# A change to a kernel

A Trainium2 kernel in Tile for eight cores. Each change is traced through the code before it is run; then its result is given, and at the end why.

## The inputs

From the reference program:

~~~python
D_MODEL = 1024
BATCH = 1
SEQ = 1024
DEPTH = 1
D_CONV = D_MODEL // 2
CONV_WIDTH = 31
M_INNER = D_MODEL // 2
M_HEADS = 4
M_HEAD_DIM = M_INNER // M_HEADS
QK_CONV_WIDTH = 4
CHUNK = 64
N_GROUPS = 4
E_PER_GROUP = 8
N_EXPERTS = N_GROUPS * E_PER_GROUP
TOP_K = 2
D_EXPERT = D_MODEL // 2
EXPERT_ROWS = 128
RMS_EPS = 1e-6
LN_EPS = 1e-5
IN_WIDTHS = (D_CONV, D_CONV, M_INNER, M_INNER, M_INNER, M_INNER, M_HEADS, M_HEADS, D_MODEL, D_MODEL)
D_IN = 2 * D_CONV + 4 * M_INNER + 2 * M_HEADS + 2 * D_MODEL
kernel_name = "hybrid_conformer_mlstm_hmoe_adaln"
_drawn_inputs = setup_float32
def setup_float32(seed: int = 0) -> dict:
    key = jax.random.key(0)
    ks = jax.random.split(key, 32)
    L, D = DEPTH, D_MODEL
    def nrm(k, shape, scale):
        return jax.random.normal(k, shape, jnp.float32) * scale
    b_if = jnp.concatenate([
        nrm(ks[6], (L, M_HEADS), 0.1),
        jnp.linspace(3.0, 6.0, M_HEADS, dtype=jnp.float32)[None, :] + nrm(ks[7], (L, M_HEADS), 0.1)], axis=-1)
    return {
        "x": nrm(ks[0], (BATCH, SEQ, D), 1.0),
        "c": nrm(ks[1], (BATCH, D), 1.0),
        "w_ada": nrm(ks[2], (L, D, 6 * D), 0.5 * D ** -0.5),
        "b_ada": nrm(ks[3], (L, 6 * D), 0.02),
        "g_norm1": 1.0 + nrm(ks[4], (L, D), 0.02),
        "w_in": nrm(ks[5], (L, D, D_IN), D ** -0.5),
        "b_if": b_if,
        "conv_dw_w": nrm(ks[8], (L, CONV_WIDTH, D_CONV), CONV_WIDTH ** -0.5),
        "conv_dw_b": nrm(ks[9], (L, D_CONV), 0.02),
        "conv_ln_g": 1.0 + nrm(ks[10], (L, D_CONV), 0.02),
        "conv_ln_b": nrm(ks[11], (L, D_CONV), 0.02),
        "w_conv_out": nrm(ks[12], (L, D_CONV, D), D_CONV ** -0.5),
        "qk_conv_w": nrm(ks[13], (L, QK_CONV_WIDTH, 2 * M_INNER), QK_CONV_WIDTH ** -0.5),
        "qk_conv_b": nrm(ks[14], (L, 2 * M_INNER), 0.02),
        "m_norm_g": 1.0 + nrm(ks[15], (L, M_INNER), 0.02),
        "w_m_out": nrm(ks[16], (L, M_INNER, D), M_INNER ** -0.5),
        "w_out": nrm(ks[17], (L, D, D), D ** -0.5),
        "g_norm2": 1.0 + nrm(ks[18], (L, D), 0.02),
        "w_rg": nrm(ks[19], (L, D, N_GROUPS), D ** -0.5),
        "b_rg": nrm(ks[20], (L, N_GROUPS), 0.01),
        "w_re": nrm(ks[21], (L, D, N_EXPERTS), D ** -0.5),
        "b_re": nrm(ks[22], (L, N_EXPERTS), 0.01),
        "w_e_gate": nrm(ks[23], (L, N_EXPERTS, D, D_EXPERT), D ** -0.5),
        "w_e_up": nrm(ks[24], (L, N_EXPERTS, D, D_EXPERT), D ** -0.5),
        "w_e_down": nrm(ks[25], (L, N_EXPERTS, D_EXPERT, D), D_EXPERT ** -0.5),
        "g_final": 1.0 + nrm(ks[26], (D,), 0.02),
    }
def setup_float32(seed=0):
    import zlib
    import numpy as np
    out = dict(_drawn_inputs(seed))
    spreads = {}
    factors = {'b_ada': 2.913,
     'g_norm1': 8.0,
     'conv_dw_b': 8.0,
     'conv_ln_g': 8.0,
     'conv_ln_b': 8.0,
     'qk_conv_b': 8.0,
     'm_norm_g': 8.0,
     'g_norm2': 5.55,
     'b_rg': 8.0,
     'b_re': 8.0,
     'g_final': 2.8}
    for name, (base, spread) in spreads.items():
        noise = np.random.default_rng([zlib.crc32(name.encode()), seed]).standard_normal(out[name].shape)
        drawn = base * np.exp(spread * noise) if base else spread * noise
        out[name] = __import__('jax').numpy.asarray(drawn.astype(out[name].dtype))
    for name, factor in factors.items():
        out[name] = (out[name] * factor).astype(out[name].dtype)
    return out
def setup_inputs():
    return {k: jnp.asarray(v).astype(jnp.bfloat16) for k, v in setup_float32(0).items()}
~~~

## The kernel

This version passes the check below. Parts that the changes do not touch are left out, as marked.

~~~python
import numpy as np
import concourse.bass as bass
from concourse import mybir
from concourse.libnrt import get_dma_mask_from_physical, logical_to_physical_core_id, PhysicalAddress
RG = [list(range(8))]
NEG = -1.0e30
def input_shard_spec():
    return {}
def _const_table():
    t = np.zeros((128, 384), np.float32)
    p = np.arange(128)
    t[:, 0:128] = np.eye(128)
    t[:, 128:256] = (p[:, None] <= p[None, :])
    t[:, 256:384] = (p[:, None] < p[None, :])
    return t
def _core_table():
    t = np.zeros((8, 128, 784), np.float32)
    p = np.arange(128)
    for c in range(8):
        par, head = c & 1, c >> 1
        t[c, :, 0] = (1 - par) * 128.0 ** -0.5
        t[c, :, 1] = par * 128.0 ** -0.5
# ... lines 23 to 32 left out
def kernel(tc, ins, outs):
    nc = tc.nc
    bf, f32, f16, fr = (mybir.dt.bfloat16, mybir.dt.float32, mybir.dt.float16, mybir.dt.float32r)
    i32, u32 = mybir.dt.int32, mybir.dt.uint32
    AF, OP, AX = mybir.ActivationFunctionType, mybir.AluOpType, mybir.AxisListType
    V, S, G, T = nc.vector, nc.scalar, nc.gpsimd, nc.tensor
    ds = bass.ds
    ctab = nc.inline_tensor(_const_table(), name="ctab")
    ptab = nc.inline_tensor(_core_table(), name="ptab")
    pid = nc.sync.partition_id()
    head = (pid >> 1).with_bounds(min_val=0, max_val=3)
    x, w_in = ins["x"], ins["w_in"]
    def bcast(ap, n):
        return ap.unsqueeze(len(ap.shape)).to_broadcast(list(ap.shape) + [n])
    def exch(o, i, pat, kind, **kw):
        with tc.collective(replica_groups=RG, shared_outs=[o], sems=1) as cc:
            (r,) = cc.sems
            inc = cc.remote_dma_broadcast_einops(o, i, remote_sem=r, **{kind: pat}, **kw)
            return cc.wait_inc(r, inc, acquire=[o])
    with (
        tc.sbuf_pool(name="keep", bufs=1) as K,
        tc.psum_pool(name="ps", bufs=8) as PS,
        tc.tile_pool(name="dr", bufs=1, space=bass.MemoryType.DRAM) as DR,
    ):
        def ps(shape, dt, name):
            return PS.tile(shape, dt, name=name, tag="b")
        def warm(src, n):
            pw_ = ps([128, 512], f32, "pw_")
            for _ in range(n):
                T.matmul(pw_[:], idb[:], src, start=True, stop=True)
        F_ = tc.sbuf_pool(name="pf", bufs=1, side="right")
        PF = F_.__enter__()
        A = tc.sbuf_pool(name="pa", bufs=1)
        PA = A.__enter__()
        X_ = tc.sbuf_pool(name="px", bufs=1)
        PX = X_.__enter__()
        pidg = nc.gpsimd.partition_id()
        headg = (pidg >> 1).with_bounds(min_val=0, max_val=3)
        rowsA = PA.tile([64, 128], bf, name="rowsA")
        rowsB = PA.tile([64, 128], bf, name="rowsB")
        V.memset(rowsB[:], 0.0)
        def ld(dst, src, eng=None):
            return (eng or nc.sync).dma_start(out=dst, in_=src)
        r128 = lambda ap: ap.rearrange("(k p) -> k p", p=128)
        ct = K.tile([128, 384], f32, name="ct")
        wsrc = ins["w_ada"][0].rearrange("(k p) c -> p k c", p=128)
        wada1 = PX.tile([128, 8, 256], bf, name="wada1")
        ld(rowsA[0:8, :], r128(ins["c"][0]))
        ld(ct[:], ctab[:, :], nc.scalar)
        ld(wada1[:], wsrc[:, :, ds(pid * 256, 256)])
        wr = PX.tile([128, 8, 840], bf, name="wr")
        wada2 = PX.tile([128, 8, 512], bf, name="wada2")
        def ldw(o, n, c0, eng):
            return ld(wr[:, :, o:o + n], w_in[0][:, ds(c0, n)].rearrange("(k p) c -> p k c", p=128), eng)
        pts = K.tile([128, 12], f32, name="pts")
        ldw(384, 128, 2048 + head * 128, nc.sync)
        ld(rowsA[8:16, :], r128(ins["g_norm1"][0]), nc.scalar)
        ld(rowsA[16:64, :], r128(ins["b_ada"][0]), nc.scalar)
        ld(pts[:], ptab[:, :, 0:12][ds(pid, 1)].rearrange("o p f -> (o p) f"))
        ldw(512, 256, 3080 + pid * 256, nc.sync)
        ldw(768, 64, 2560 + pid * 64, nc.sync)
        ld(wr[:, :, 832:840], w_in[0][:, 3072:3080].rearrange("(k p) c -> p k c", p=128), nc.scalar)
        xts, xld = [], []
        for j in range(8):
            xt = PX.tile([128, 1024], bf, name="xt", bufs=7)
            xld.append(ld(xt[:], x[0][128 * j:128 * j + 128, :], nc.sync))
            xts.append(xt)
        qb = ins["qk_conv_b"][0].rearrange("(o c) -> o c", o=1)
# ... lines 101 to 108 left out
        ld(rowsB[18:22, :], ins["qk_conv_w"][0][:, ds(headg * 128 + 512, 128)], nc.gpsimd)
        ldw(256, 64, pid * 64, nc.sync)
        ldw(320, 64, 512 + pid * 64, nc.sync)
        ldw(0, 128, 1024 + head * 128, nc.sync)
        ldw(128, 128, 1536 + head * 128, nc.sync)
        late = ld(wada2[:], wsrc[:, :, ds(pid * 512 + 2048, 512)])
        pt = PA.tile([128, 784], f32, name="pt")
        ld(pt[:, 12:784], ptab[:, :, 12:784][ds(pid, 1)].rearrange("o p f -> (o p) f"))
        dww = PA.tile([128, 64], bf, name="dww")
        V.memset(dww[:], 0.0)
        ld(dww[0:31, :], ins["conv_dw_w"][0][:, ds(pid * 64, 64)])
        bdw = PA.tile([128, 64], bf, name="bdw")
        V.memset(bdw[:], 0.0)
        ld(bdw[0:1, :], ins["conv_dw_b"][0].rearrange("(o c) -> o c", o=1)[:, ds(pid * 64, 64)])
        bif8 = PA.tile([128, 8], bf, name="bif8")
        ld(bif8[:], ins["b_if"][0:1, :].to_broadcast([128, 8]))
        brt = PA.tile([128, 36], bf, name="brt")
        ld(brt[:, 0:4], ins["b_rg"][0:1, :].to_broadcast([128, 4]))
        ld(brt[:, 4:36], ins["b_re"][0:1, :].to_broadcast([128, 32]))
        xo = K.tile([128, 1024], bf, name="xo")
        ld(xo[:], x[0][ds(pid * 128, 128), :])
        wrt_b = PA.tile([128, 8, 36], bf, name="wrt_b")
        ld(wrt_b[:, :, 0:4], ins["w_rg"][0].rearrange("(k p) c -> p k c", p=128))
        ld(wrt_b[:, :, 4:36], ins["w_re"][0].rearrange("(k p) c -> p k c", p=128))
        wts = []
        def load_expert(pool, e, offs=None):
            out, dmas = [], []
            for q, (nm, key, kt, n) in enumerate((("wg", "w_e_gate", 8, 512), ("wu", "w_e_up", 8, 512), ("wd", "w_e_down", 4, 1024))):
                kw = {} if offs is None else {"offset": offs + 8192 * q}
                t = pool.tile([128, kt, n], bf, name=f"{nm}{e}", **kw)
                src = ins[key][0][ds(pid + 8 * e, 1)].rearrange("o (k p) f -> p (o k) f", p=128)
                for h in range(2):
                    sl = slice(h * kt // 2, (h + 1) * kt // 2)
                    dmas.append((t[:, sl, :], src[:, sl, :]))
                out.append(t)
            wts.append(out)
            return dmas
        def fill(pieces, behind=None):
            ds_ = [ld(*p) for p in pieces]
            if behind is not None:
                after(ds_, behind)
        def after(insts, name):
            for q in insts:
                tc.add_manual_dep(q.ins, name.ins.name, mybir.DependencyInfo(mybir.DependencyClass.Sync, mybir.DependencyReason.DATA), reason="order of loads")
        def follow(i, o):
            tc.add_manual_dep(i.ins, o.ins.name, mybir.DependencyInfo(mybir.DependencyClass.NoSync, mybir.DependencyReason.DATA), reason="order on the engine")
        wout = PF.tile([128, 8, 1024], fr, name="wout", offset=0)
# ... lines 156 to 158 left out
        ybufs = [DR.tile([1024, 512], bf, name=f"ybuf{h}") for h in range(2)]
        zt = PA.tile([128, 64], bf, name="zt")
# ... lines 161 to 164 left out
        idb = K.tile([128, 128], bf, name="idb")
        V.tensor_copy(idb[:], idf)
        nhf = K.tile([128, 8], f32, name="nhf")
        V.memset(nhf[:], -0.5)
        def rsq(out, ms, n=1):
            G.tensor_tensor(out, ms, nhf[:, 0:n], op=OP.pow)
        cols = K.tile([128, 128], f32, name="cols")
        prc = ps([128, 8], bf, "prc")
        T.transpose(prc[:], rowsA[0:8, :], idb[0:8, 0:8])
        cc8 = PA.tile([128, 8], f32, name="cc8")
        V.tensor_copy(cc8[:], prc[:])
        sc = PA.tile([128, 8], f32, name="sc")
        th = PA.tile([128, 8], f32, name="th")
        S.activation(th[:], cc8[:], AF.Tanh, scale=0.5)
        V.tensor_scalar(th[:], th[:], 1.0, 0.5, op0=OP.add, op1=OP.mult)
        V.tensor_tensor(sc[:], th[:], cc8[:], op=OP.mult)
        cs = PA.tile([128, 8, 2], f16, name="cs")
        V.tensor_copy(cs[:, :, 0], sc[:])
        V.tensor_tensor(cs[:, :, 1], sc[:], cs[:, :, 0], op=OP.subtract)
        def matvec(w, n, name):
# ... lines 185 to 188 left out
            snd = K.tile([128, n], f32, name="ms" + name)
            mt = PA.tile([128, n, 2], f32, name="mt" + name)
# ... lines 191 to 194 left out
            rcv = K.tile([128, 8, n], f32, name="mr" + name)
# ... lines 196 to 201 left out
        ss = PA.tile([128, 8], f32, name="ss")
        rstd = PA.tile([128, 8], f32, name="rstd")
        junk = PX.tile([128, 1024], bf, name="junk")
        xT = PX.tile([128, 8, 1024], fr, name="xT")
        xord, sq0 = [], []
        def x_tile(j):
            px = ps([128, 8, 128], bf, "px")
            for k in range(8):
                T.transpose(px[:, k, :], xts[j][:, 128 * k:128 * k + 128], idb[:])
            i = (V.tensor_copy if j > 1 else S.copy)(xT[:, :, 128 * j:128 * j + 128], px[:])
            xord.append(i)
            if j > 1:
                follow(i, scaled)
            i = S.activation(junk[:], xts[j][:], AF.Square, accum_out=ss[:, j:j + 1])
            if j:
                follow(i, xord[1])
            else:
                sq0.append(i)
        def rstd_half(h):
            c = slice(4 * h, 4 * h + 4)
            i = G.tensor_scalar(rstd[:, c], ss[:, c], 1.0 / 1024, 1e-6, op0=OP.mult, op1=OP.add)
            tc.add_manual_dep(i.ins, mwait.ins.name, mybir.DependencyInfo(mybir.DependencyClass.NoSync, mybir.DependencyReason.DATA), reason="after the exchange")
            rsq(rstd[:, c], rstd[:, c], 4)
        rbc = PX.tile([128, 1024], f32, name="rbc")
        def rbc_half(h):
            p1 = ps([128, 512], f32, "p1")
            for j4 in range(4):
                j = 4 * h + j4
                T.matmul(p1[:, 128 * j4:128 * j4 + 128], rstd[:, j:j + 1].to_broadcast([128, 128]), idf, start=True, stop=True)
            S.copy(rbc[:, 512 * h:512 * h + 512], p1[:])
        mod = K.tile([128, 48], f32, name="mod")
        V.tensor_tensor(mod[:, 0:16], mr1[:].rearrange("p r f -> p (r f)"), cols[:, 16:32], op=OP.add)
        a1 = K.tile([128, 8], f32, name="a1")
        V.scalar_tensor_tensor(a1[:], mod[:, 8:16], 1.0, cols[:, 8:16], op0=OP.add, op1=OP.mult)
        sh16 = K.tile([128, 8], f16, name="sh16")
        V.tensor_copy(sh16[:], mod[:, 0:8])
        wc = PX.tile([128, 8, 384], fr, name="wc")
        wt = PX.tile([128, 8, 452], fr, name="wt")
        for k in range(8):
            scaled = V.tensor_scalar(wt[:, k, 0:448], wr[:, k, 384:832], a1[:, k:k + 1], None, op0=OP.mult)
        ifm = PA.tile([128, 8, 2, 4], f32, name="ifm")
        V.tensor_tensor(ifm[:], wr[:, :, 832:840].rearrange("p k (a b) -> p k a b", a=2),
                        pts[:, 4:12].rearrange("p (a b) -> p a b", a=2).unsqueeze(1).to_broadcast([128, 8, 2, 4]), op=OP.mult)
        ifs = PA.tile([128, 8, 2], f32, name="ifs")
        V.tensor_reduce(ifs[:], ifm[:], axis=AX.X, op=OP.add)
        ifb = PA.tile([128, 8, 2], bf, name="ifb")
# ... lines 248 to 251 left out
        sht = PX.tile([128, 452], f32, name="sht")
        vt = PA.tile([128, 8, 130], fr, name="vt")
        cst = PA.tile([128, 2], f32, name="cst")
# ... lines 255 to 257 left out
        gsend = PA.tile([128, 8, 320], f16, name="gsend")
        ift = PA.tile([128, 8, 4], f32, name="ift")
        def setup_columns():
# ... lines 261 to 267 left out
            shc = PA.tile([128, 4], f32, name="shc")
            V.tensor_copy(shc[:, 0:3], psh[:, 0:3])
            V.tensor_scalar(shc[:, 3:4], shc[:, 2:3], 0.5, None, op0=OP.mult)
            nsh = PA.tile([128, 2], f32, name="nsh")
            V.tensor_scalar(nsh[:], shc[:, 0:2], -1.0, None, op0=OP.mult)
            qkb = PA.tile([128, 2], f32, name="qkb")
# ... lines 274 to 277 left out
            dw2 = PA.tile([32, 128], bf, name="dw2")
            i = V.tensor_copy(dw2[:].rearrange("p (d c) -> p d c", d=2), dww[0:32, :].unsqueeze(1).to_broadcast([32, 2, 64]))
            follow(i, xord[7])
            T.matmul(pw[:], dw2[:], idb[0:32, 0:32], start=True, stop=True)
            wl = PA.tile([128, 32], f32, name="wl")
            V.tensor_scalar(wl[:], pw[:], 0.5, None, op0=OP.mult)
            wp = PA.tile([128, 16], f32, name="wp")
# ... lines 285 to 287 left out
            D = PA.tile([128, 16, 64], f16, name="D")
# ... lines 289 to 291 left out
            for g in range(2):
                dq = PA.tile([128, 4, 128], f16, name=f"dq{g}")
# ... lines 294 to 297 left out
        x_tile(1)
        follow(sq0[0], xord[1])
        pt_ = ps([128, 450], f32, "pt_")
        for k in range(8):
# ... lines 302 to 309 left out
        for j in range(8):
# ... lines 311 to 316 left out
            if j >= 2 and j % 2 == 0:
                for k in range((j - 2) // 2 * 3, min(8, (j - 2) // 2 * 3 + 3)):
                    S.activation(wc[:, k, :], wr[:, k, 0:384], AF.Copy, scale=a1[:, k:k + 1])
            if j == 5:
                sc_ = setup_columns()
# ... lines 322 to 326 left out
            zj = PX.tile([128, 452], f32, name="zj", bufs=2)
            V.scalar_tensor_tensor(zj[:], pz[:], rstd[:, j:j + 1], sht[:], op0=OP.mult, op1=OP.add)
            S.activation(gsend[:, j, :], zj[:, 128:448], AF.Tanh, scale=0.5)
            S.copy(vt[:, j, 0:128], zj[:, 0:128])
            G.tensor_copy(ift[:, j, :], zj[:, 448:452])
        shc, nsh, qkb, D, dqs = (sc_[k] for k in ("shc", "nsh", "qkb", "D", "dqs"))
        U = PA.tile([128, 1064], f16, name="U")
        V.memset(U[:, 0:33], 0.0)
        for h in range(2):
            hs = slice(512 * h, 512 * h + 512)
            pz = ps([128, 512], f32, "pz")
            for k in range(8):
                T.matmul(pz[:], wc[:, k, 256:384], xT[:, k, hs], start=k == 0, stop=k == 7)
            tz = PX.tile([128, 512], f32, name="tz", bufs=2)
            V.tensor_tensor(tz[:], pz[:], rbc[:, hs], op=OP.mult)
            tb = PX.tile([64, 512], f32, name="tb", bufs=2)
            S.activation(tb[:], tz[64:128, :], AF.Tanh, scale=0.5, bias=shc[64:128, 3:4])
            V.tensor_scalar(tz[0:64, :], tz[0:64, :], shc[0:64, 2:3], None, op0=OP.add)
            V.scalar_tensor_tensor(U[0:64, 32 + 512 * h:544 + 512 * h], tb[:], 1.0, tz[0:64, :], op0=OP.add, op1=OP.mult)
            S.copy(U[64:128, 33 + 512 * h:545 + 512 * h], U[0:64, 32 + 512 * h:544 + 512 * h])
        qk = []
        for g in range(2):
            raw = PA.tile([128, 1032], f16, name=f"raw{g}")
            V.tensor_copy(raw[:, 0:8], nsh[:, g:g + 1].to_broadcast([128, 8]))
            qk.append(raw)
        def qk_half(g, h):
            pz = ps([128, 512], f32, "pz")
            for k in range(8):
                T.matmul(pz[:], wc[:, k, 128 * g:128 * g + 128], xT[:, k, 512 * h:512 * h + 512], start=k == 0, stop=k == 7)
            V.tensor_tensor(qk[g][:, 8 + 512 * h:520 + 512 * h], pz[:], rbc[:, 512 * h:512 * h + 512], op=OP.mult)
        bsel = PA.tile([128, 2, 4], f32, name="bsel")
        i = V.tensor_tensor(bsel[:], bif8[:].rearrange("p (a b) -> p a b", a=2), pts[:, 4:12].rearrange("p (a b) -> p a b", a=2), op=OP.mult)
        follow(i, xord[7])
        bia = PA.tile([128, 2], f32, name="bia")
        V.tensor_reduce(bia[:], bsel[:], axis=AX.X, op=OP.add)
        ig = PA.tile([128, 2, 8], f32, name="ig")
        V.tensor_tensor(ig[:].rearrange("p a j -> p j a"), ift[:, :, 0:2], ift[:, :, 2:4], op=OP.add)
        V.tensor_tensor(ig[:], ig[:], bcast(bia[:], 8), op=OP.add)
        ab = PA.tile([128, 8], f32, name="ab")
        V.scalar_tensor_tensor(ab[:], ig[:, 1, :], -1.0, ig[:, 1, :], op0=OP.mult, op1=OP.max)
        S.activation(ab[:], ab[:], AF.Exp, scale=-1.0)
        S.activation(ab[:], ab[:], AF.Ln, bias=1.0)
        lf = PA.tile([128, 8], f32, name="lf")
# ... lines 370 to 374 left out
        Fs = PA.tile([8, 256], f32, name="Fs")
# ... lines 376 to 379 left out
        off = PA.tile([8, 1], f32, name="off")
        V.tensor_copy(off[:], po[:])
        F = PA.tile([8, 128], f32, name="F")
        V.tensor_scalar(F[:], Fs[:, 0:128], off[:], None, op0=OP.add)
        gr = PA.tile([8, 128], f32, name="gr")
        V.tensor_tensor(gr[:], Fs[:, 128:256], F[:], op=OP.subtract)
        cm = PA.tile([8, 128], f32, name="cm")
        V.tensor_tensor_scan(cm[:], gr[:], gr[:], 0.0, op0=OP.max, op1=OP.max)
        onesb = PA.tile([128, 128], bf, name="onesb")
        V.memset(onesb[:], 1.0)
        csend = PA.tile([128, 8, 64], f32, name="csend")
        pcv = ps([128, 8, 64], f32, "pcv")
        for j in range(8):
# ... lines 393 to 396 left out
            if j == 3:
                ptm = ps([8, 8], f32, "ptm")
                T.matmul(ptm[:], cm[:, 127:128].to_broadcast([8, 8]), idf[0:8, 0:8], start=True, stop=True)
                tm = PA.tile([8, 8], f32, name="tm")
                V.tensor_tensor(tm[:], ptm[:], tri[0:8, 0:8], op=OP.mult)
                tms = PA.tile([8, 8], f32, name="tms")
                sl = PA.tile([8, 8], f32, name="sl")
                V.tensor_scalar(sl[:], tri[0:8, 0:8], -1.0, 1.0, op0=OP.mult, op1=OP.add)
                V.tensor_tensor(tms[:], ptm[:], sl[:], op=OP.mult)
                pmx = PA.tile([8, 1], f32, name="pmx")
                V.tensor_reduce(pmx[:], tms[:], axis=AX.X, op=OP.max)
                nM = PA.tile([8, 128], f32, name="nM")
                V.tensor_scalar(nM[:], cm[:], pmx[:], -1.0, op0=OP.max, op1=OP.mult)
                nmt = PA.tile([8, 128], f32, name="nmt")
# ... lines 411 to 414 left out
        nmb = PA.tile([128, 512], f32, name="nmb")
# ... lines 416 to 419 left out
        gc = PA.tile([128, 12], f32, name="gc")
# ... lines 421 to 424 left out
        flo = PA.tile([128, 4], f32, name="flo")
        S.activation(flo[:], gc[:, 8:12], AF.Exp)
        dgA = PA.tile([128, 2, 512], f32, name="dgA")
# ... lines 428 to 430 left out
        grcv = K.tile([128, 8, 320], f16, name="grcv")
# ... lines 432 to 434 left out
        bc = K.tile([128, 5, 8], f32, name="bc")
# ... lines 436 to 440 left out
        crcv = K.tile([128, 8, 64], f32, name="crcv")
        cwait = exch(crcv[:], csend[:], "R p S f -> S p R f", "rearrange")
        X_.__exit__(None, None, None)
        W_ = tc.sbuf_pool(name="pw", bufs=1, side="right", reuse_waits="tile")
        PW = W_.__enter__()
        Y_ = tc.sbuf_pool(name="py", bufs=1, reuse_waits="tile")
        PY = Y_.__enter__()
        wco = PW.tile([128, 4, 1024], bf, name="wco", offset=0)
        ld(wco[:], ins["w_conv_out"][0].rearrange("(k p) c -> p k c", p=128))
        wmo = PW.tile([128, 4, 1024], bf, name="wmo", offset=8192)
        ld(wmo[:], ins["w_m_out"][0].rearrange("(k p) c -> p k c", p=128))
        ex0 = load_expert(PW, 0, 16384)
        fill(ex0[0:2], cwait)
        Es = []
        for s in range(8):
            i0 = s // 2
            n = 512 - 128 * i0
            E = PY.tile([128, n], f32, name=f"E{s}")
# ... lines 459 to 462 left out
        qT = PA.tile([128, 512], f16, name="qT")
        kT = PA.tile([128, 1024], f16, name="kT")
        for g in range(2):
            dq = dqs[g]
            for h in range(2):
# ... lines 468 to 472 left out
                else:
                    qs = PY.tile([128, 2, 2, 128], f32, name="qs", bufs=2)
                    S.activation(qs[:].rearrange("p a b c -> p (a b c)"), pq[:], AF.Silu, bias=qkb[:, 0:1])
                    q0 = PY.tile([128, 2, 128], f32, name="q0", bufs=2)
# ... lines 477 to 479 left out
        P = [PY.tile([128, 512 - 128 * (q // 2)], fr, name=f"P{q}") for q in range(8)]
# ... lines 481 to 486 left out
        hs_ = PY.tile([128, 8, 128], f32, name="hs_")
# ... lines 488 to 492 left out
        den = PY.tile([128, 4], f32, name="den")
# ... lines 494 to 498 left out
        dpar = PY.tile([128, 2, 4], f32, name="dpar")
        for a in range(2):
            V.tensor_scalar(dpar[:, a, :], den[:], pts[:, 2 + a:3 + a], None, op0=OP.mult)
        for i in range(4):
            for a in range(2):
                if a:
                    S.activation(hs_[:, 2 * i + a, :], pav[i // 2][:, i % 2, 0:128], AF.Copy, scale=dpar[:, a, i:i + 1])
                else:
                    V.tensor_scalar(hs_[:, 2 * i + a, :], pav[i // 2][:, i % 2, 0:128], dpar[:, a, i:i + 1], None, op0=OP.mult)
        hrcv = K.tile([128, 8, 128], f32, name="hrcv")
        hwait = exch(hrcv[:], hs_[:], "R p S f -> S p R f", "rearrange")
        wrt = K.tile([128, 8, 36], f32, name="wrt")
        G.tensor_copy(wrt[:], wrt_b[:])
        brf = K.tile([128, 36], f32, name="brf")
        G.tensor_copy(brf[:], brt[:])
        bcf = bc[:].rearrange("p m k -> p (m k)")
        hml = K.tile([128, 3, 40], bf, name="hml")
        hmr = K.tile([128, 40], f32, name="hmr")
# ... lines 517 to 521 left out
        sel = K.tile([120, 40], bf, name="sel")
# ... lines 523 to 526 left out
        hmT = K.tile([120, 128], bf, name="hmT")
        S.copy(hmT[:], phm[:])
        def row_bc(dst, m, behind=None):
            for h in range(2):
                pb = ps([128, 512], f32, "pb")
                for k4 in range(4):
                    c = 8 * m + 4 * h + k4
                    i = T.matmul(pb[:, 128 * k4:128 * k4 + 128], sel[:, c:c + 1].to_broadcast([120, 128]), hmT[:], start=True, stop=True)
                    if behind is not None:
                        follow(i, behind)
                S.copy(dst[:, 512 * h:512 * h + 512], pb[:])
        def layer_stats(pool, src, n, out, name):
            st = pool.tile([128, 6], f32, name="bn" + name, bufs=2)
            V.bn_stats(st[:], src)
            V.bn_aggr(out, st[:])
        mv = PY.tile([128, 2], f32, name="mv")
        layer_stats(PY, crcv[:].rearrange("p r c -> p (r c)"), 512, mv[:], "c")
        rs = PY.tile([128, 1], f32, name="rs")
        V.tensor_scalar(rs[:], mv[:, 1:2], 1e-5, None, op0=OP.add)
        rsq(rs[:], rs[:])
        un = PY.tile([128, 512], f32, name="un")
        V.tensor_scalar(un[:], crcv[:].rearrange("p r c -> p (r c)"), mv[:, 0:1], rs[:], op0=OP.subtract, op1=OP.mult)
        pu = ps([128, 4, 128], f32, "pu")
        uT = PY.tile([128, 4, 128], f32, name="uT")
        uh = PY.tile([128, 2, 4, 128], bf, name="uh")
        for k in range(4):
            T.transpose(pu[:, k, :], un[:, 128 * k:128 * k + 128], idf)
        for k in range(4):
            S.activation(uT[:, k, :], pu[:, k, :], AF.Silu, scale=cols[:, 64 + k:65 + k], bias=cols[:, 68 + k:69 + k])
        row1 = PW.tile([128, 1024], f32, name="row1", offset=65536)
        row_bc(row1[:], 0)
        hm = PY.tile([128, 4, 128], f32, name="hm")
        hv = hrcv[:].rearrange("p (h a) c -> p h a c", a=2)
        V.tensor_tensor(hm[:], hv[:, :, 0, :], hv[:, :, 1, :], op=OP.add)
        mh = PY.tile([128, 4, 2], f32, name="mh")
        for h in range(4):
            layer_stats(PY, hm[:, h, :], 128, mh[:, h, :], "h")
        rh = PY.tile([128, 4], f32, name="rh")
        hstat = V.tensor_scalar(rh[:], mh[:, :, 1], 1e-5, None, op0=OP.add)
        rsq(rh[:], rh[:], 4)
        follow(V.tensor_copy(uh[:, 0], uT[:]), hstat)
        V.tensor_tensor(uh[:, 1], uT[:], uh[:, 0], op=OP.subtract)
        pyas = []
        for h in range(2):
            hs = slice(512 * h, 512 * h + 512)
            pya = ps([128, 512], f32, "pya")
            for k in range(8):
                T.matmul(pya[:], uh[:, k // 4, k % 4, :], wco[:, k % 4, hs], start=k == 0, stop=k == 7)
            pyas.append(pya)
        for h in range(4):
            V.tensor_scalar(hm[:, h, :], hm[:, h, :], mh[:, h, 0:1], rh[:, h:h + 1], op0=OP.subtract, op1=OP.mult)
        ho = PY.tile([128, 512], f32, name="un")
# ... lines 579 to 581 left out
        hT = PY.tile([128, 2, 4, 128], bf, name="hT")
        for k in range(4):
            T.transpose(ph[:, k, :], ho[:, 128 * k:128 * k + 128], idf)
        mg5 = PY.tile([128, 4], f32, name="mg5")
# ... lines 586 to 590 left out
        for h in range(2):
            pya = pyas[h]
            t1 = PY.tile([128, 512], f32, name="t1", bufs=2)
            t1i = V.scalar_tensor_tensor(t1[:].rearrange("p (r c) -> p r c", r=2), grcv[:, 2 * h:2 * h + 2, 0:256], 1.0,
                                   pya[:].rearrange("p (r c) -> p r c", r=2), op0=OP.add, op1=OP.mult)
            t1s.append(t1)
            follow(t1i, hdone)
        mg = PY.tile([128, 1024], f32, name="hs_")
        for h in range(2):
            hs = slice(512 * h, 512 * h + 512)
            pyb = ps([128, 512], f32, "pyb")
            for k in range(8):
                T.matmul(pyb[:], hT[:, k // 4, k % 4, :], wmo[:, k % 4, hs], start=k == 0, stop=k == 7)
            t2 = PY.tile([128, 512], f32, name="t2", bufs=2)
            V.scalar_tensor_tensor(t2[:].rearrange("p (r c) -> p r c", r=2), grcv[:, 4 + 2 * h:6 + 2 * h, 0:256], 1.0,
                                   pyb[:].rearrange("p (r c) -> p r c", r=2), op0=OP.add, op1=OP.mult)
            G.tensor_tensor(mg[:, hs], t1s[h][:], t2[:], op=OP.add)
        pmTs = []
        for h in range(2):
# ... lines 610 to 617 left out
        B_ = tc.sbuf_pool(name="pb", bufs=1, reuse_waits="tile")
        PB = B_.__enter__()
        fill(ex0[2:], hwait)
        fill(load_expert(PW, 1, 40960), hwait)
        W2_ = tc.sbuf_pool(name="pw2", bufs=1, side="right", reuse_waits="tile")
        PW2 = W2_.__enter__()
        ex2 = load_expert(PW2, 2)
        fill(ex2[:4], hwait)
        gtb = K2.tile([128, 2, 1024], f32, name="gtb")
        mT = PB.tile([128, 8, 128], fr, name="mT")
        for h in range(2):
            (S.copy if h else V.tensor_copy)(mT[:, 4 * h:4 * h + 4, :], pmTs[h][:])
        x1 = K2.tile([128, 1024], f32, name="x1")
        s22 = PB.tile([128, 2], f32, name="s22")
        for h in range(2):
            hs = slice(512 * h, 512 * h + 512)
            py = ps([128, 512], f32, "py")
            for k in range(8):
                T.matmul(py[:], mT[:, k, :], wout[:, k, hs], start=k == 0, stop=k == 7)
            V.tensor_tensor(x1[:, hs], py[:], row1[:, hs], op=OP.mult)
            V.tensor_tensor(x1[:, hs], x1[:, hs], xo[:, hs], op=OP.add)
            jk = PB.tile([128, 512], bf, name="jk")
            S.activation(jk[:], x1[:, hs], AF.Square, accum_out=s22[:, h:h + 1])
        rows2 = PB.tile([128, 2, 1024], f32, name="rows2")
        row_bc(rows2[:, 0], 1)
        row_bc(rows2[:, 1], 2)
        s2 = PB.tile([128, 1], f32, name="s2")
# ... lines 645 to 647 left out
        h2 = PB.tile([128, 1024], f32, name="h2")
        V.tensor_scalar(h2[:, 0:512], x1[:, 0:512], s2[:], None, op0=OP.mult)
        S.activation(h2[:, 512:1024], x1[:, 512:1024], AF.Copy, scale=s2[:])
        h2b = PB.tile([128, 1024], bf, name="h2b")
        for h, eng in ((0, V), (1, G)):
            hs = slice(512 * h, 512 * h + 512)
            tm_ = PB.tile([128, 512], f32, name=f"h2m{h}")
            if h:
                eng.tensor_tensor(tm_[:], h2[:, hs], rows2[:, 0, hs], op=OP.mult)
            else:
                eng.scalar_tensor_tensor(tm_[:], x1[:, hs], s2[:], rows2[:, 0, hs], op0=OP.mult, op1=OP.mult)
            eng.tensor_tensor(h2b[:, hs], tm_[:], rows2[:, 1, hs], op=OP.add)
        h2all = DR.tile([1024, 1024], bf, name="h2all")
        exch(h2all[:], h2b[:], "R p f -> S (R p) f", "repeat")
        h2T = PB.tile([128, 8, 128], f32, name="h2T")
        for h in range(2):
# ... lines 664 to 666 left out
            for k4 in range(4):
                k = 4 * h + k4
                if h:
                    S.activation(h2T[:, k, :], pmT[:, k4, :], AF.Identity, scale=bc[:, 1, k:k + 1], bias=bc[:, 2, k:k + 1])
                else:
                    V.tensor_scalar(h2T[:, k, :], pmT[:, k4, :], bc[:, 1, k:k + 1], bc[:, 2, k:k + 1], op0=OP.mult, op1=OP.add)
        pl = ps([128, 36], f32, "pl")
        for k in range(8):
            routed = T.matmul(pl[:], h2T[:, k, :], wrt[:, k, :], start=k == 0, stop=k == 7)
        lg = PB.tile([128, 36], f32, name="lg")
        V.tensor_tensor(lg[:], pl[:], brf[:], op=OP.add)
        gm = PB.tile([128, 1], f32, name="gm")
        V.tensor_reduce(gm[:], lg[:, 0:4], axis=AX.X, op=OP.max)
        oh = PB.tile([128, 4], f32, name="oh")
        V.tensor_scalar(oh[:], lg[:, 0:4], gm[:], None, op0=OP.is_equal)
        tg = PB.tile([128, 4], f32, name="tg")
        V.tensor_scalar(tg[:], lg[:, 0:4], gm[:], None, op0=OP.subtract)
        S.activation(tg[:], tg[:], AF.Tanh, scale=0.5)
        tq = PB.tile([128, 4], f32, name="tq")
        V.tensor_scalar(tq[:], tg[:], -1.0, 1.0, op0=OP.mult, op1=OP.add)
        V.reciprocal(tq[:], tq[:])
        V.scalar_tensor_tensor(tg[:], tg[:], 1.0, tq[:], op0=OP.add, op1=OP.mult)
        pg = PB.tile([128, 1], f32, name="pg")
        V.tensor_reduce(pg[:], tg[:], axis=AX.X, op=OP.add)
        V.reciprocal(pg[:], pg[:])
        pen = PB.tile([128, 4], f32, name="pen")
        V.tensor_scalar(pen[:], oh[:], -1.0, -NEG, op0=OP.add, op1=OP.mult)
        lm = PB.tile([128, 4, 8], f32, name="lm")
# ... lines 695 to 697 left out
        m8 = PB.tile([128, 8], f32, name="m8")
        V.max(m8[:], lmf)
        dd = PB.tile([128, 2], f32, name="dd")
        V.tensor_tensor(dd[:, 0:1], m8[:, 0:1], m8[:, 1:2], op=OP.subtract)
        V.tensor_scalar(dd[:, 1:2], dd[:, 0:1], -1.0, None, op0=OP.mult)
        S.activation(dd[:], dd[:], AF.Tanh, scale=0.5)
        V.tensor_scalar(dd[:], dd[:], 1.0, 0.5, op0=OP.add, op1=OP.mult)
        V.tensor_scalar(dd[:], dd[:], pg[:], None, op0=OP.mult)
        e1 = PB.tile([128, 32], f32, name="e1")
        e2 = PB.tile([128, 32], f32, name="e2")
        V.tensor_scalar(e1[:], lmf, m8[:, 0:1], dd[:, 0:1], op0=OP.is_equal, op1=OP.mult)
        V.tensor_scalar(e2[:], lmf, m8[:, 1:2], dd[:, 1:2], op0=OP.is_equal, op1=OP.mult)
        rsend = PB.tile([128, 8, 4], f32, name="rsend")
        V.tensor_tensor(rsend[:].rearrange("p s e -> p e s"), e1[:].rearrange("p (e s) -> p e s", e=4), e2[:].rearrange("p (e s) -> p e s", e=4), op=OP.add)
        rw = K2.tile([128, 8, 4], f32, name="rw")
        wi = exch(rw[:], rsend[:], "R p S f -> S p R f", "rearrange")
        row_bc(gtb[:, 0], 3, routed)
        row_bc(gtb[:, 1], 4, routed)
        ex3 = load_expert(PF, 3, 0)
        fill(ex3[:2])
        fill(ex3[2:4], wi)
        B_.__exit__(None, None, None)
        M_ = tc.sbuf_pool(name="pm", bufs=1, reuse_waits="tile")
        PC = M_.__enter__()
        iot = PC.tile([128, 640], f16, name="iot")
        G.iota(iot[:], pattern=[[1, 640]], base=0, channel_multiplier=0, allow_small_or_imprecise_dtypes=True)
        base = PC.tile([128, 4], f32, name="base")
        G.iota(base[:], pattern=[[128, 4]], base=1, channel_multiplier=0, allow_small_or_imprecise_dtypes=True)
        ones_b = PC.tile([128, 128], bf, name="ones_b")
        V.memset(ones_b[:], 1.0)
        stri_b = PC.tile([128, 128], bf, name="stri_b")
        V.tensor_copy(stri_b[:], stri)
        tw = PC.tile([128, 8, 9], bf, name="tw")
# ... lines 731 to 733 left out
        ind = PC.tile([128, 8, 4], bf, name="ind")
# ... lines 735 to 741 left out
        wtok = PC.tile([128, 8], f32, name="wtok")
# ... lines 743 to 746 left out
        rks = PC.tile([128, 9, 4], f32, name="rks")
        V.tensor_copy(rks[:], prk[:])
        rk = rks[:, 0:8, :]
        t0 = PC.tile([128, 8, 4], f32, name="t0")
        t1_ = PC.tile([128, 8, 4], f32, name="t1_")
        isx = PC.tile([128, 8, 4], f32, name="isx")
        slot = PC.tile([128, 8], f32, name="slot")
        slx = PC.tile([128, 8], f32, name="slx")
# ... lines 755 to 760 left out
        oh = PC.tile([128, 8, 512], bf, name="oh")
        for j in range(8):
            V.tensor_scalar(oh[:, j, :], iot[:, 0:512], slot[:, j:j + 1], None, op0=OP.is_equal)
        def index(p_, n, iug, ius, wsl, name, tiles=None):
            sl, ix = tiles or (PC.tile([128, n, 9], f32, name="sl" + name), PC.tile([128, n], f32, name="ix" + name))
            V.tensor_copy(sl[:], p_)
            V.scalar_tensor_tensor(ix[:], sl[:, :, 0], 128.0, sl[:, :, 1], op0=OP.mult, op1=OP.add)
            V.tensor_copy(iug[:], ix[:])
            V.tensor_scalar(ix[:], ix[:], 2048.0, None, op0=OP.add)
            V.scalar_tensor_tensor(ix[:], sl[:, :, 4], -2048.0, ix[:], op0=OP.mult, op1=OP.add)
            V.tensor_copy(ius[:], ix[:])
            V.tensor_tensor(wsl[:], sl[:, :, 2], sl[:, :, 3], op=OP.add)
            return sl
        gathers = []
        def fetch(iug, c, name, bufs=1, xg=None):
            xg = xg or PC.tile([128, 1024], bf, name=name, bufs=bufs)
            gathers.append(G.indirect_dma_start(out=xg[:], out_offset=None, in_=h2all[:], in_offset=bass.IndirectOffsetOnAxis(ap=iug[:, c:c + 1], axis=0)))
            return xg
        def scatter(ys, h, ius, c):
            return G.indirect_dma_start(out=ybufs[h][:], out_offset=bass.IndirectOffsetOnAxis(ap=ius[:, c:c + 1], axis=0),
                                        in_=ys[:], in_offset=None, bounds_check=1023, oob_is_err=False)
        def turn(xg, name, eng, bufs=1, xT=None):
            pxg = ps([128, 8, 128], bf, "pxg")
            for k in range(8):
                T.transpose(pxg[:, k, :], xg[:, 128 * k:128 * k + 128], idb[:])
            xT = xT or PC.tile([128, 8, 128], bf, name=name, bufs=bufs)
            eng(xT[:], pxg[:])
            return xT
        def gate_up(e, xT, mask, name, bufs=1):
            wg, wu, wd = wts[e]
            pg_ = ps([128, 512], f32, "pg_")
            pu_ = ps([128, 512], f32, "pu_")
            for fs in (slice(0, 512),):
                for (w, p_) in ((wg, pg_), (wu, pu_)):
                    for k in range(8):
                        T.matmul(p_[:, fs], xT[:, k, :], w[:, k, fs], start=k == 0, stop=k == 7)
            sg = PC.tile([128, 512], f32, name="sg" + name, bufs=bufs)
            if mask is None:
                S.activation(sg[:], pg_[:], AF.Silu)
            hb = PC.tile([128, 512], bf, name="hb" + name, bufs=bufs)
            if mask is None:
                V.tensor_tensor(hb[:], sg[:], pu_[:], op=OP.mult)
            else:
                for fs in (slice(0, 256), slice(256, 512)):
                    S.activation(sg[:, fs], pg_[:, fs], AF.Silu)
                    V.scalar_tensor_tensor(hb[:, fs], sg[:, fs], mask, pu_[:, fs], op0=OP.mult, op1=OP.mult)
            return hb
        def turn_h(hb, hT, eng):
            phb = ps([128, 4, 128], bf, "phb")
            for f in range(4):
                T.transpose(phb[:, f, :], hb[:, 128 * f:128 * f + 128], idb[:])
            eng(hT, phb[:])
        iug = PC.tile([128, 4], u32, name="iug")
        ius = PC.tile([128, 4], u32, name="ius")
        wsl = PC.tile([128, 4], f32, name="wsl")
        pi = ps([128, 4, 9], f32, "pi")
        for e in range(4):
            for j in range(8):
                T.matmul(pi[:, e, :], oh[:, j, 128 * e:128 * e + 128], tw[:, j, :], start=j == 0, stop=j == 7)
        index(pi[:], 4, iug, ius, wsl, "m")
        xgs = [fetch(iug, e, "xg", 4) for e in range(4)]
        ov = PC.tile([128, 5], f32, name="ov")
        V.memset(ov[:, 0:1], 0.0)
        V.tensor_scalar(ov[:, 1:5], rks[:, 8, :], -128.0, 0.0, op0=OP.add, op1=OP.max)
        cn = PC.tile([1, 4], f32, name="cn")
        V.tensor_scalar(cn[:], ov[0:1, 1:5], 0.0, None, op0=OP.is_gt)
        for e in range(2, -1, -1):
            V.scalar_tensor_tensor(cn[:, e:e + 1], cn[:, e + 1:e + 2], 2.0, cn[:, e:e + 1], op0=OP.mult, op1=OP.add)
        for e in range(1, 4):
            V.tensor_tensor(ov[:, e + 1:e + 2], ov[:, e + 1:e + 2], ov[:, e:e + 1], op=OP.add)
        cni = PC.tile([1, 1], i32, name="cni")
        V.scalar_tensor_tensor(cni[:], ov[0:1, 4:5], 16.0, cn[:, 0:1], op0=OP.mult, op1=OP.add)
        ovb = PC.tile([128, 4], f32, name="ovb")
        V.tensor_scalar(ovb[:], ov[:, 0:4], -127.0, None, op0=OP.add)
        V.tensor_tensor(t1_[:], rk, ovb[:].unsqueeze(1).to_broadcast([128, 8, 4]), op=OP.add)
        V.tensor_tensor(isx[:], isx[:], t1_[:], op=OP.mult)
        V.tensor_reduce(slx[:], isx[:], axis=AX.X, op=OP.add)
        V.tensor_scalar(slx[:], slx[:], -1.0, None, op0=OP.add)
        ohx = PC.tile([128, 8, 128], bf, name="ohx")
        xt_ = (PC.tile([128, 1], u32, name="ugx"), PC.tile([128, 1], u32, name="usx"), PC.tile([128, 1], f32, name="wsx"))
        slb = (PC.tile([128, 1, 9], f32, name="slx_"), PC.tile([128, 1], f32, name="ixx"))
        xgx = PC.tile([128, 1024], bf, name="xgx")
        xTx = PC.tile([128, 8, 128], bf, name="xTx")
        ya = PC.tile([128, 1024], f32, name="ya")
        G.memset(ya[:], 0.0)
        def xindex(sx):
            for j in range(8):
                V.tensor_scalar(ohx[:, j, :], iot[:, 0:128], sx[:, j:j + 1], None, op0=OP.is_equal)
            pix = ps([128, 1, 9], f32, "pi")
            for j in range(8):
                T.matmul(pix[:, 0, :], ohx[:, j, :], tw[:, j, :], start=j == 0, stop=j == 7)
            sl = index(pix[:], 1, *xt_, "x", slb)
            return xt_, sl, fetch(xt_[0], 0, None, xg=xgx)
        scat = [[], []]
        def apart(i, h):
            for o in scat[h]:
                tc.declare_no_dep(i.ins, o.ins, reason="the blocks of a core hold disjoint tokens")
            scat[h].append(i)
        def xpass(t, sl, e):
            hb = gate_up(e, xTx, sl[:, 0, 5 + e:6 + e], "x")
            hT = PC.tile([128, 4, 128], bf, name="hTx")
            turn_h(hb, hT[:], V.tensor_copy)
            for h in range(2):
                hs = slice(512 * h, 512 * h + 512)
                pd = ps([128, 512], f32, "pd")
                for f in range(4):
                    T.matmul(pd[:], hT[:, f, :], wts[e][2][:, f, hs], start=f == 0, stop=f == 3)
                V.scalar_tensor_tensor(ya[:, hs], pd[:], t[2][:], ya[:, hs], op0=OP.mult, op1=OP.add)
        def xout(t):
            for h in range(2):
                ys = PC.tile([128, 512], bf, name="ysx", bufs=2)
                V.tensor_tensor(ys[:], ya[:, 512 * h:512 * h + 512], gtb[:, 0, 512 * h:512 * h + 512], op=OP.mult)
                i = scatter(ys, h, t[1], 0)
                apart(i, h)
        word = nc.values_load(cni[0:1, 0:1], min_val=0, max_val=16399)
        with tc.If((word >> 4) > 128):
            slx2 = PC.tile([128, 8], f32, name="slx2")
            V.tensor_copy(slx2[:], slx[:])
            with tc.For_i(128, word >> 4, 128):
                V.tensor_scalar(slx2[:], slx2[:], -128.0, None, op0=OP.add)
                t, sl, xg = xindex(slx2)
                turn(xg, None, V.tensor_copy, xT=xTx)
                for e in range(4):
                    xpass(t, sl, e)
                xout(t)
                V.memset(ya[:], 0.0)
        t, sl, xg = first = xindex(slx)
        fill(ex2[4:] + ex3[4:], gathers[-1])
        hall = PC.tile([128, 4, 4, 128], bf, name="oh")
        xTs, hbs = [], []
        xTs.append(turn(xgs[0], "xT", V.tensor_copy, 2))
        for e in range(4):
            if e < 3:
                xTs.append(turn(xgs[e + 1], "xT", S.copy if e == 0 else V.tensor_copy, 2))
            hbs.append(gate_up(e, xTs[e], None, "", 2))
            if e == 3:
                turn(first[2], None, V.tensor_copy, xT=xTx)
            if e:
                turn_h(hbs[e - 1], hall[:, e - 1], V.tensor_copy)
        turn_h(hbs[3], hall[:, 3], V.tensor_copy)
        for pair in range(2):
            with tc.If((word & (3 << 2 * pair)) > 0):
                for e in (2 * pair, 2 * pair + 1):
                    with tc.If((word & (1 << e)) > 0):
                        xpass(t, sl, e)
        with tc.If(word > 0):
            xout(t)
        yrs = [PW.tile([128, 8, 512], bf, name=f"yr{h}", offset=8192 * h) for h in range(2)]
        with tc.collective(replica_groups=RG, shared_outs=[yrs[0][:], yrs[1][:]], sems=2) as cc:
            incs = []
            for h in range(2):
                hs = slice(512 * h, 512 * h + 512)
                for e in range(4):
                    ys = PC.tile([128, 512], bf, name="ys", bufs=4)
                    pd = ps([128, 512], f32, "pd")
                    for f in range(4):
                        T.matmul(pd[:], hall[:, e, f, :], wts[e][2][:, f, hs], start=f == 0, stop=f == 3)
                    V.scalar_tensor_tensor(ys[:], pd[:], wsl[:, e:e + 1], gtb[:, 0, hs], op0=OP.mult, op1=OP.mult)
                    i = scatter(ys, h, ius, e)
                    apart(i, h)
                incs.append(cc.remote_dma_broadcast_einops(yrs[h][:], ybufs[h][:].rearrange("(s p) f -> p s f", p=128), remote_sem=cc.sems[h], rearrange="R p S f -> S p R f"))
            for h in range(2):
                cc.wait_inc(cc.sems[h], incs[h], acquire=[yrs[h][:]])
        M_.__exit__(None, None, None)
        D_ = tc.sbuf_pool(name="pd", bufs=1, reuse_waits="tile")
        PC = D_.__enter__()
        x2 = PC.tile([128, 1024], f32, name="x2")
        x2g = PC.tile([128, 1024], f32, name="x2g")
        s33 = PC.tile([128, 2], f32, name="s33")
        for h in range(2):
            hs = slice(512 * h, 512 * h + 512)
            pyr = ps([128, 512], f32, "pyr")
            for r in range(6):
                T.matmul(pyr[:], idb[:], yrs[h][:, r, :], start=r == 0, stop=r == 5)
            for r in (6, 7):
                V.tensor_tensor(x1[:, hs], yrs[h][:, r, :], x1[:, hs], op=OP.add)
            if h == 0:
                warm(yrs[0][:, 0, :], 8)
            V.tensor_tensor(x2[:, hs], pyr[:], x1[:, hs], op=OP.add)
            jk2 = PC.tile([128, 512], bf, name="jk2")
            S.activation(jk2[:], x2[:, hs], AF.Square, scale=1.0 / 32, accum_out=s33[:, h:h + 1])
            V.tensor_tensor(x2g[:, hs], x2[:, hs], gtb[:, 1, hs], op=OP.mult)
        s3 = PC.tile([128, 1], f32, name="s3")
        V.scalar_tensor_tensor(s3[:], s33[:, 0:1], 1e-6, s33[:, 1:2], op0=OP.add, op1=OP.add)
        rsq(s3[:], s3[:])
        obs = [PC.tile([128, 512], bf, name=f"ob{h}") for h in range(2)]
        V.tensor_scalar(obs[0][:], x2g[:, 0:512], s3[:], None, op0=OP.mult)
        S.activation(obs[1][:], x2g[:, 512:1024], AF.Copy, scale=s3[:])
        with tc.collective(replica_groups=RG, shared_outs=[o[:] for o in yrs], sems=2) as cc:
            for arm in tc.SwitchCoreId([mybir.EngineType.Pool]):
                rank = arm.logical % 8
                phys = [logical_to_physical_core_id(arm.logical - rank + q, arm.node_id_4) for q in range(8)]
                masks = [get_dma_mask_from_physical(q, phys[0]) for q in phys]
                to = PhysicalAddress.from_phys(phys[0])
                for h in range(2):
                    cc.remote_dma(yrs[h][:, rank, :], obs[h][:], remote_sem=cc.sems[h], pid=to.pnc, routing_id=to.rid, dma_engine_mask=masks[rank])
                for h in range(2):
                    if rank == 0:
                        cc.wait_inc(cc.sems[h], sum(m.bit_count() for m in masks), acquire=[yrs[h][:]])
        for h in range(2):
            (nc.sync if h else nc.scalar).dma_start(out=outs[0][0].rearrange("(r p) d -> p r d", p=128)[:, :, 512 * h:512 * h + 512], in_=yrs[h][:])
        D_.__exit__(None, None, None)
        K2_.__exit__(None, None, None)
        W2_.__exit__(None, None, None)
        W_.__exit__(None, None, None)
        F_.__exit__(None, None, None)
~~~

## The check

Each version is built for the chip and then run in the instruction-level simulator with its race detector on. The run must end, and the outputs must be finite and agree with the reference within bounds. A version can fail by a data race, a semaphore race, a deadlock, NaN or inf, wrong values, a read of memory that it has not written, or a refusal by the build. The simulator fills memory that was never written with NaN and refuses most reads of bytes that still belong to an earlier tile. Tile gives a tile its slot at its first write; tiles of one tag take their slots in the order in which the code first writes them, while other ready work may be reordered; a deadlock over slots is found when the kernel is built.

## Change 1, to the kernel above

~~~diff
--- before.py
+++ after.py
@@ -933,32 +933,39 @@
             for r in range(6):
                 T.matmul(pyr[:], idb[:], yrs[h][:, r, :], start=r == 0, stop=r == 5)
             for r in (6, 7):
-                V.tensor_tensor(x1[:, hs], yrs[h][:, r, :], x1[:, hs], op=OP.add)
+                i = V.tensor_tensor(x1[:, hs], yrs[h][:, r, :], x1[:, hs], op=OP.add)
+                if h and r == 6:
+                    follow(i, half0)
             if h == 0:
                 warm(yrs[0][:, 0, :], 8)
             V.tensor_tensor(x2[:, hs], pyr[:], x1[:, hs], op=OP.add)
             jk2 = PC.tile([128, 512], bf, name="jk2")
             S.activation(jk2[:], x2[:, hs], AF.Square, scale=1.0 / 32, accum_out=s33[:, h:h + 1])
-            V.tensor_tensor(x2g[:, hs], x2[:, hs], gtb[:, 1, hs], op=OP.mult)
+            half0 = V.tensor_tensor(x2g[:, hs], x2[:, hs], gtb[:, 1, hs], op=OP.mult)
         s3 = PC.tile([128, 1], f32, name="s3")
         V.scalar_tensor_tensor(s3[:], s33[:, 0:1], 1e-6, s33[:, 1:2], op0=OP.add, op1=OP.add)
         rsq(s3[:], s3[:])
-        obs = [PC.tile([128, 512], bf, name=f"ob{h}") for h in range(2)]
-        V.tensor_scalar(obs[0][:], x2g[:, 0:512], s3[:], None, op0=OP.mult)
-        S.activation(obs[1][:], x2g[:, 512:1024], AF.Copy, scale=s3[:])
-        with tc.collective(replica_groups=RG, shared_outs=[o[:] for o in yrs], sems=2) as cc:
+        cuts = (slice(0, 256), slice(256, 512), slice(512, 1024))
+        ob = [PC.tile([128, c.stop - c.start], bf, name=f"ob{i}") for i, c in enumerate(cuts)]
+        fin = [yrs[0][:, :, 0:256], yrs[0][:, :, 256:512], yrs[1][:]]
+        for i, c in enumerate(cuts):
+            if i == 1:
+                S.activation(ob[i][:], x2g[:, c], AF.Copy, scale=s3[:])
+            else:
+                V.tensor_scalar(ob[i][:], x2g[:, c], s3[:], None, op0=OP.mult)
+        with tc.collective(replica_groups=RG, shared_outs=fin, sems=3) as cc:
             for arm in tc.SwitchCoreId([mybir.EngineType.Pool]):
                 rank = arm.logical % 8
                 phys = [logical_to_physical_core_id(arm.logical - rank + q, arm.node_id_4) for q in range(8)]
                 masks = [get_dma_mask_from_physical(q, phys[0]) for q in phys]
                 to = PhysicalAddress.from_phys(phys[0])
-                for h in range(2):
-                    cc.remote_dma(yrs[h][:, rank, :], obs[h][:], remote_sem=cc.sems[h], pid=to.pnc, routing_id=to.rid, dma_engine_mask=masks[rank])
-                for h in range(2):
+                for h in range(3):
+                    cc.remote_dma(fin[h][:, rank, :], ob[h][:], remote_sem=cc.sems[h], pid=to.pnc, routing_id=to.rid, dma_engine_mask=masks[rank])
+                for h in range(3):
                     if rank == 0:
-                        cc.wait_inc(cc.sems[h], sum(m.bit_count() for m in masks), acquire=[yrs[h][:]])
-        for h in range(2):
-            (nc.sync if h else nc.scalar).dma_start(out=outs[0][0].rearrange("(r p) d -> p r d", p=128)[:, :, 512 * h:512 * h + 512], in_=yrs[h][:])
+                        cc.wait_inc(cc.sems[h], sum(m.bit_count() for m in masks), acquire=[fin[h]])
+        for h, c in enumerate(cuts):
+            (nc.sync if h % 2 else nc.scalar).dma_start(out=outs[0][0].rearrange("(r p) d -> p r d", p=128)[:, :, c], in_=fin[h])
         D_.__exit__(None, None, None)
         K2_.__exit__(None, None, None)
         W2_.__exit__(None, None, None)
~~~

### Trace

1. The hunks, in the diff's order.
 - Residual loop: the `x1` addition is bound to `i`. At `h == 1, r == 6` it gets `follow(i, half0)`. No buffer changes.
 - The `x2g` product is bound to `half0`. No buffer changes.
 - `obs` (two tiles of [128, 512] bf16, pool `pd`) becomes `ob`, tags `ob0`, `ob1`, `ob2`, widths 256, 256, 512. `fin` is three APs over `yrs[0]`, `yrs[0]` and `yrs[1]`.
 - Scaling by `s3` now takes three instructions: Vector, Scalar, Vector.
 - The collective now has `shared_outs=fin, sems=3`, three `remote_dma` calls and three waits on rank 0.
 - The output stores go from two to three: scalar, sync, scalar.

2. `follow(i, half0)`: is `half0` bound before it is used? At h=0 the test `h and r == 6` is false for r=6 and r=7, and the trip ends with `half0 = V.tensor_tensor(x2g[:, hs], ...)` on columns 0:512. At h=1, r=6 the name holds that h=0 product. At r=7 the test is false again. The rebinding at the end of h=1 is read by nothing. The name is bound when it is needed.

3. Can the new edge close a cycle? It makes the h=1 addition into `x1[:, 512:1024]` come after the h=0 product into `x2g[:, 0:512]`. That product reads `x2[:, 0:512]` and `gtb[:, 1, 0:512]`. `x2[:, 0:512]` needs `pyr` of h=0 and both h=0 additions, which read only `yrs[0]` and the low half of `x1`. None of these needs the h=1 addition. Of the `yrs` buffers, the matmuls of h=1 need `yrs[1]` alone. `pyr` uses tag `b` with 8 slots. The h=0 bank is read by the `x2` addition, which waits on nothing new. In source order, too, `half0` precedes `i`. There is no cycle.

4. The edge is `NoSync`, so does it stand in for a wait that is needed? The Trainium skill warns that two Vector instructions without a semaphore do not make a read-after-write safe. Here `i` reads `yrs[1][:, 6, :]` and `x1[:, 512:1024]`, while `half0` writes `x2g[:, 0:512]`, so there are no shared bytes. The real dependencies (r=7 after r=6 on `x1`, `x2` after r=7) are still found from the accesses. The edge only orders the queue.

5. Scaling, run by hand.
 - i=0: Vector, `ob0[:]` [128, 256] from `x2g[:, 0:256]`.
 - i=1: Scalar, `ob1[:]` [128, 256] from `x2g[:, 256:512]`, `AF.Copy` with `scale=s3[:]`.
 - i=2: Vector, `ob2[:]` [128, 512] from `x2g[:, 512:1024]`.
 Columns 0:1024 are covered once, and every source column was written by the two trips of the loop. `s3` is a [128, 1] f32 written through `rsq`, as both engines' per-partition operand. The inputs and outputs are in SBUF, and both engines may read and write there. The shapes agree.

6. Space and names. The old tiles took 2 × 1024 B per partition; the new ones take 512 + 512 + 1024 = 2048 B, so there is no growth. Tags `ob0` to `ob2` are each used once in `pd`, so no slot is shared. `obs` has no remaining reader. The loop variable `i` overwrites an outer name; `fetch` and `scatter` take `c` as a parameter and are not called afterwards. `bcast`, `follow` and the rest read neither. No closure is disturbed.

7. Remote writes. `fin[h][:, rank, :]`, with h=0, rank=0, is `yrs[0][:, 0, 0:256]`, shape [128, 256], against `ob0` [128, 256]. With h=1, rank=3 it is `yrs[0][:, 3, 256:512]` against `ob1`. With h=2, rank=7 it is `yrs[1][:, 7, :]`, [128, 512], against `ob2`. All match. The offsets inside a partition differ by rank × 1024 B plus 0 or 512 B. Partitions come from dim 0 only, as the Trainium skill's SBUF page requires. 24 blocks (8 ranks × 3) tile the two 8 KiB buffers of core 0 without overlap.

8. Could a remote write reach core 0 while it still reads `yrs`? The readers are the six `pyr` matmuls per half, the r=6 and r=7 additions and `warm(yrs[0][:, 0, :], 8)`. Each of them on `yrs[0]` covers a full row of 512 columns, so it overlaps both `fin[0]` and `fin[1]`. Both are named in `shared_outs`, as is `yrs[1][:]`. The union of `fin` equals what the old list covered, byte for byte, so no reader drops out of the handshake. The new `follow` delays some of these readers but leaves them within the tracked set.

9. Semaphore counts. Each of the 8 senders issues one `remote_dma` on `cc.sems[0]`, one on `sems[1]` and one on `sems[2]`, each with `masks[rank]`. The count expected on each is `sum(m.bit_count() for m in masks)`. Splitting the former h=0 transfer in two would spoil the count if both halves shared a semaphore, but each half has its own. For one sender's two halves this also respects the DMA page's warning about two transfers in flight on one semaphore. Does the narrower row change the count? The mask is `masks[rank]` for both widths, and the expected count is taken from the masks alone. The count per transfer is the same as before.

10. Waiting. Rank 0 issues its three sends and then waits for 0, 1 and 2. Other ranks send and do not wait. Every send precedes every wait in the arm, so no sender waits on another's wait. The three semaphores can be met in any arrival order. No hang follows.

11. `fin[0]` and `fin[1]` interleave in one tile: row r holds 512 B of one, then 512 B of the other. Could a store of `fin[0]` meet an unfinished write to `fin[1]`? The bytes are disjoint. Each store reads exactly the region its own `acquire=[fin[h]]` covers. If the dependency tracking were coarser than bytes, it would only make the store wait for the later acquire. All three acquires are written before the stores, so this adds delay and no cycle. Whether the builder refuses two slices of one tile in `shared_outs` is not shown by any printed line, and the Trainium skill does not say; it remains a small uncertainty.

12. Stores. `rearrange("(r p) d -> p r d", p=128)[:, :, c]` gives [128, 8, 256], [128, 8, 256] and [128, 8, 512], matching `fin[h]`. h=0 and h=2 go from scalar, h=1 from sync. The destination columns 0:256, 256:512 and 512:1024 are disjoint, so completion order between them does not matter. These are plain copies without a cast. On cores other than 0 the bytes of `yrs` were all written by the earlier collective, so nothing unwritten is read.

13. Weighing. No certain fault was found. The riskiest access is the interleaved pair of remote writes into `yrs[0]` on core 0. It is closed by separate semaphores and by `cc.wait_inc(cc.sems[h], ..., acquire=[fin[h]])`, with each store reading only `fin[h]`. The values are the same products cut at different columns. The remaining doubt is an unseen rule on sliced `shared_outs`. The forecast is that the version passes.

Verdict before the run: it passes the check (chance of passing: 85 in 100).

### Result

The version passed the check.

## Why change 1 passed

A near version read memory that it had not written, or went out of bounds:

~~~text
concourse.bass_interp.WorkerFailure: Worker process crashed during simulation: 2 (exit code 1), 3 (exit code 1), 4 (exit code 1), 5 (exit code 1), 6 (exit code 1), 7 (exit code 1), 8 (exit code 1)
Worker 2 raised RuntimeError: Attempt to read data for sbuf tensor fin0_2433 (id: 302) accessed memory that's potentially conflicting with
- wg0_937 (line 138, id: 112)
(The other workers' errors are in this exception's `raised`, and on stderr.)
~~~

From that version to this one:

~~~diff
--- before.py
+++ after.py
@@ -946,7 +946,7 @@
         V.scalar_tensor_tensor(s3[:], s33[:, 0:1], 1e-6, s33[:, 1:2], op0=OP.add, op1=OP.add)
         rsq(s3[:], s3[:])
-        cuts = (slice(0, 256), slice(256, 640), slice(640, 1024))
+        cuts = (slice(0, 256), slice(256, 512), slice(512, 1024))
         ob = [PC.tile([128, c.stop - c.start], bf, name=f"ob{i}") for i, c in enumerate(cuts)]
-        fin = [PW.tile([128, 8, c.stop - c.start], bf, name=f"fin{i}", offset=16384 + 16 * c.start) for i, c in enumerate(cuts)]
+        fin = [yrs[0][:, :, 0:256], yrs[0][:, :, 256:512], yrs[1][:]]
         for i, c in enumerate(cuts):
             if i == 1:
@@ -954,5 +954,5 @@
             else:
                 V.tensor_scalar(ob[i][:], x2g[:, c], s3[:], None, op0=OP.mult)
-        with tc.collective(replica_groups=RG, shared_outs=[o[:] for o in fin], sems=3) as cc:
+        with tc.collective(replica_groups=RG, shared_outs=fin, sems=3) as cc:
             for arm in tc.SwitchCoreId([mybir.EngineType.Pool]):
                 rank = arm.logical % 8
@@ -964,7 +964,7 @@
                 for h in range(3):
                     if rank == 0:
-                        cc.wait_inc(cc.sems[h], sum(m.bit_count() for m in masks), acquire=[fin[h][:]])
+                        cc.wait_inc(cc.sems[h], sum(m.bit_count() for m in masks), acquire=[fin[h]])
         for h, c in enumerate(cuts):
-            (nc.sync if h % 2 else nc.scalar).dma_start(out=outs[0][0].rearrange("(r p) d -> p r d", p=128)[:, :, c], in_=fin[h][:])
+            (nc.sync if h % 2 else nc.scalar).dma_start(out=outs[0][0].rearrange("(r p) d -> p r d", p=128)[:, :, c], in_=fin[h])
         D_.__exit__(None, None, None)
         K2_.__exit__(None, None, None)
~~~

The easiest place to break is the output stores on cores 1 to 7. They stand outside the arms, so every core runs `in_=fin[h]`, yet each send goes to `phys[0]`: only core 0 receives the last exchange, and `cc.wait_inc` under `if rank == 0` only declares a count and writes nothing elsewhere. So the bytes of `fin` must already hold data under their own tile on the other cores.

`fin = [yrs[0][:, :, 0:256], yrs[0][:, :, 256:512], yrs[1][:]]` secures that. The earlier exchange, `rearrange="R p S f -> S p R f"`, is a push by which every core receives eight blocks of 512 columns in each of `yrs[0]` and `yrs[1]`: 8192 B per partition each, all written.

The near version made fresh tiles with `PW.tile(..., offset=16384 + 16 * c.start)`. Its `fin0` takes 4096 B at 16384, where `load_expert(PW, 0, 16384)` put `wg0`. Nothing writes `fin0` on cores 1 to 7, so its read meets `wg0`'s bytes: `sbuf tensor fin0_2433` against `wg0_937`. Workers 2 to 8 crashed and worker 1, likely core 0, is not listed. The deciding rule, from the check and the message, is that the simulator refuses most reads of bytes still belonging to an earlier tile, this one among them. This pass settles nothing about a chip.

The trace in hindsight. The forecast was right. Step 12 decided it: "On cores other than 0 the bytes of `yrs` were all written by the earlier collective". The near run bears that out, though step 13 ranked the interleaved writes on core 0 as riskier.

Step 10 is false in "Rank 0 issues its three sends and then waits for 0, 1 and 2": `cc.wait_inc` here executes nothing and holds no engine; later accesses to the `acquire=` buffers wait. No hang follows either way.

Step 8's handshake rests on unseen builder behaviour. The result settles step 11's doubt: two slices of one tile in `shared_outs` are accepted.

To carry over. When a gather writes its landing buffer on one core but all cores run the store that reads it, check on each other core who wrote those bytes under that tile's name before the read.
